# A change to a kernel

A Trainium2 kernel in Tile for eight cores. Each change is traced through the code before it is run; then its result is given, and at the end why.

## The inputs

From the reference program:

~~~python
D_MODEL = 1024
BATCH = 1
SEQ = 256
DEPTH = 1
D_MIX = D_MODEL
ATT_WIDTH = D_MIX // 2
RET_WIDTH = D_MIX - ATT_WIDTH
ATT_HEADS = 8
ATT_KV_HEADS = 2
ATT_HEAD_DIM = ATT_WIDTH // ATT_HEADS
IDX_HEADS = 4
IDX_DIM = 64
TOPK_MAX = 256
Q_BLOCK = 128
RET_HEADS = 4
RET_HEAD_DIM = RET_WIDTH // RET_HEADS
RET_CHUNK = 128
ROPE_BASE = 10000.0
N_BUCKETS = 32
MAX_DISTANCE = 128
N_EXPERTS = 32
TOP_K = 4
D_FF = D_MODEL
SWIGLU_ALPHA = 1.702
SWIGLU_LIMIT = 7.0
MOE_BLOCK = 256
LN_EPS = 1e-5
DN_ALPHA = (2 * DEPTH) ** 0.25
DN_BETA = (8 * DEPTH) ** -0.25
IN_SPLITS = (ATT_WIDTH, ATT_KV_HEADS * ATT_HEAD_DIM, ATT_KV_HEADS * ATT_HEAD_DIM,
             IDX_HEADS * IDX_DIM, IDX_DIM, IDX_HEADS,
             RET_WIDTH, RET_WIDTH, RET_WIDTH, RET_WIDTH)
D_IN = sum(IN_SPLITS)
kernel_name = "dsa_retention_hybrid_moe_deepnorm"
_drawn_inputs = setup_float32
def setup_float32(seed: int = 0) -> dict:
    key = jax.random.key(0)
    ks = jax.random.split(key, 20)
    f32 = jnp.float32
    D = D_MODEL
    nrm = lambda k, s: jax.random.normal(k, s, f32)
    col_scale = np.ones((D_IN,), np.float32)
    offs = np.concatenate([[0], np.cumsum(IN_SPLITS)])
    for j in (2, 8):
        col_scale[offs[j]:offs[j + 1]] = DN_BETA
    w_in = nrm(ks[3], (DEPTH, D, D_IN)) * D ** -0.5 * jnp.asarray(col_scale)
    return {
        "x": nrm(ks[0], (BATCH, SEQ, D)),
        "c": nrm(ks[1], (BATCH, D)),
        "rel_bias": nrm(ks[2], (N_BUCKETS, ATT_HEADS)) * 0.5,
        "w_ada": nrm(ks[4], (DEPTH, D, 6 * D)) * D ** -0.5 * 0.2,
        "b_ada": nrm(ks[5], (DEPTH, 6 * D)) * 0.01,
        "w_in": w_in,
        "ret_norm_g": 1.0 + 0.05 * nrm(ks[6], (DEPTH, RET_WIDTH)),
        "w_out": nrm(ks[7], (DEPTH, D_MIX, D)) * D_MIX ** -0.5 * DN_BETA,
        "ln1_g": 1.0 + 0.05 * nrm(ks[8], (DEPTH, D)),
        "ln1_b": 0.01 * nrm(ks[9], (DEPTH, D)),
        "w_router": nrm(ks[10], (DEPTH, D, N_EXPERTS)) * D ** -0.5,
        "b_router": 0.01 * nrm(ks[11], (DEPTH, N_EXPERTS)),
        "w_gate_up": nrm(ks[12], (DEPTH, N_EXPERTS, D, 2 * D_FF)) * D ** -0.5 * DN_BETA,
        "b_gate_up": 0.01 * nrm(ks[13], (DEPTH, N_EXPERTS, 2 * D_FF)),
        "w_down": nrm(ks[14], (DEPTH, N_EXPERTS, D_FF, D)) * D_FF ** -0.5 * DN_BETA,
        "b_down": 0.01 * nrm(ks[15], (DEPTH, N_EXPERTS, D)),
        "ln2_g": 1.0 + 0.05 * nrm(ks[16], (DEPTH, D)),
        "ln2_b": 0.01 * nrm(ks[17], (DEPTH, D)),
    }
def setup_float32(seed=0):
    import zlib
    import numpy as np
    out = dict(_drawn_inputs(seed))
    spreads = {}
    factors = {'b_ada': 4.021,
     'ret_norm_g': 4.169,
     'ln1_b': 4.172,
     'b_router': 7.644,
     'b_gate_up': 25.749,
     'b_down': 8.0,
     'ln2_b': 5.761,
     'rel_bias': 2.757}
    for name, (base, spread) in spreads.items():
        noise = np.random.default_rng([zlib.crc32(name.encode()), seed]).standard_normal(out[name].shape)
        drawn = base * np.exp(spread * noise) if base else spread * noise
        out[name] = __import__('jax').numpy.asarray(drawn.astype(out[name].dtype))
    for name, factor in factors.items():
        out[name] = (out[name] * factor).astype(out[name].dtype)
    return out
def setup_inputs():
    return {k: jnp.asarray(v).astype(jnp.bfloat16) for k, v in setup_float32(0).items()}
~~~

## The kernel

This version passes the check below.

~~~python
import math
from contextlib import ExitStack
import ml_dtypes
import numpy as np
import concourse.tile as tile
from concourse import bass, mybir
F32 = mybir.dt.float32
BF = mybir.dt.bfloat16
I32 = mybir.dt.int32
ACT = mybir.ActivationFunctionType
ALU = mybir.AluOpType
AXX = mybir.AxisListType.X
AX = ("core_a", "core_b", "hbm")
G8 = [list(range(8))]
NEG = -1.0e30
TAKEN = -3.0e38
ALPHA = 2.0 ** 0.25
EPS = 1e-5
EPS_A = EPS / (ALPHA * ALPHA)
KB = 1024
ET = mybir.EngineType
def input_shard_spec():
    return {
        "c": (None, AX),
        "w_ada": (None, AX, None),
        "w_out": (None, None, AX),
        "w_gate_up": (None, AX, None, None),
        "b_gate_up": (None, AX, None),
        "w_down": (None, AX, None, None),
        "b_down": (None, AX, None),
    }
def _bucket(n):
    n = np.maximum(n, 0)
    nf = np.maximum(n, 1).astype(np.float32)
    large = 16 + (np.log(nf / np.float32(16)) / np.float32(math.log(128 / 16)) * np.float32(16)).astype(np.int32)
    return np.where(n < 16, n, np.minimum(large, 31))
def _constants():
    bf = ml_dtypes.bfloat16
    inv = 1.0 / (10000.0 ** (np.arange(0, 128, 2, dtype=np.float32) / 128))
    ang = np.arange(256, dtype=np.float32)[None, :] * inv[:, None]
    cos, sin = np.cos(ang), np.sin(ang)
    p = np.arange(128)
    m4 = 0.25 * (p[:, None] % 32 == p[None, :] % 32)
    su = np.zeros((128, 2, 32), np.float32)
    for u in range(2):
        su[p, u, 16 * u + p % 16] = 1.0
    wide = np.concatenate([np.concatenate([cos, cos]), np.concatenate([-sin, sin])], 1)
    hot = np.zeros((32, 512), np.float32)
    k = np.arange(256)
    hot[_bucket(255 - k), k] = 1.0
    q_of = p // 32
    q4 = np.zeros((8, 128), np.float32)
    q4[:4] = q_of[None, :] == np.arange(4)[:, None]
    ind = np.zeros((8, 2, 128), np.float32)
    for e in range(4):
        ind[e, e // 2, (e % 2) * 64:(e % 2) * 64 + 64] = 1.0
    core, small = [], []
    for r in range(8):
        g = 1.0 - 2.0 ** (-5.0 - (r // 2))
        ti = (r % 2) * 128 + np.arange(128)
        tj = np.arange(256)
        d = ti[None, :] - tj[:, None]
        dec = np.where(d >= 0, np.exp(np.maximum(d, 0) * math.log(g)), 0.0) * 128.0 ** -0.5
        dec = dec.reshape(2, 128, 128).transpose(1, 0, 2).reshape(128, 256)
        sel = np.zeros((128, 240), np.float32)
        sel[16 * r + np.arange(16), 112 + np.arange(16)] = 1.0
        core.append(np.concatenate([wide, dec, sel, m4, su.reshape(128, 64)], 1))
        sg = np.zeros((8, 128), np.float32)
        sg[r] = 1.0
        small.append(np.concatenate([q4, ind.reshape(8, 256), sg], 1))
    return hot.astype(bf), np.stack(core).astype(bf), np.stack(small).astype(bf)
class _Region:
    def __init__(self, pool, start, size):
        self.pool, self.at, self.end = pool, start, start + size
    def __call__(self, name, shape, dtype):
        n = int(np.prod(shape[1:])) * (4 if dtype == F32 else 2)
        t = self.pool.tile(list(shape), dtype, name=name, offset=self.at, tag=name)
        self.at += (n + 31) // 32 * 32
        assert self.at <= self.end, (name, self.at - self.end)
        return t
def kernel(tc, ins, outs):
    nc = tc.nc
    pid = nc.partition_id()
    hot_c, core_c, small_c = _constants()
    hot_d = nc.inline_tensor(hot_c, name="hot_c")
    core_d = nc.inline_tensor(core_c, name="core_c")
    small_d = nc.inline_tensor(small_c, name="small_c")
    V, S, P, PE, SP = nc.vector, nc.scalar, nc.gpsimd, nc.tensor, nc.sync
    mm = PE.matmul
    with tc.sbuf_pool(name="sb", bufs=1) as pool, tc.psum_pool(name="ps", bufs=1) as pp, tc.tile_pool(name="dr", bufs=1, space=bass.MemoryType.DRAM) as dp:
        def at(name, shape, dtype, off):
            return pool.tile(list(shape), dtype, name=name, offset=off, tag=name)
        early = _Region(pool, 96 * KB, 32 * KB)
        mid = _Region(pool, 128 * KB, 16 * KB)
        late = _Region(pool, 144 * KB, 32 * KB)
        perm = _Region(pool, 176 * KB, 212800 - 188 * KB)
        WORK = 212800 - 12 * KB
        work = _Region(pool, WORK, 12 * KB)
        def bank(tag, shape, dtype=F32, bufs=None):
            n = {"A": 2, "B": 4, "C": 2}[tag]
            return pp.tile(list(shape), dtype, name="ps" + tag, tag=tag, bufs=n)
        order = ExitStack()
        order.enter_context(tc.manual_schedule(engines={ET.PE, ET.DVE, ET.Activation, ET.Pool, ET.SP}))
        stream = []
        def ld(out, in_, size):
            d = SP.dma_start(out=out, in_=in_)
            if len(stream) < 4:
                stream.append((d, 0))
                return
            total = size
            for o, n in reversed(stream):
                total += n
                if total > 4 * 256 * KB:
                    tc.add_manual_dep(
                        d.ins, o.ins.name,
                        mybir.DependencyInfo(mybir.DependencyClass.Sync, mybir.DependencyReason.DATA), reason="pace")
                    break
            stream.append((d, size))
        c_col = perm("c_col", [128, 1], BF)
        wada = early("wada", [128, 6144], BF)
        x_sb = mid("x_sb", [128, 2, 1024], BF)
        vrow = mid("vrow", [128, 128], BF)
        relb = late("relb", [32, 8], BF)
        hot = late("hot", [32, 512], BF)
        ld(wada[:, 0:2048], ins["w_ada"][0, :, 0:2048], 512 * KB)
        ld(c_col[:], ins["c"].rearrange("o p -> p o"), 16 * KB)
        ld(x_sb[:], ins["x"][0].rearrange("(u p) d -> p u d", p=128), 512 * KB)
        S.preload_act_table_set("natural_log_exp_and_others")
        S.dma_start(out=relb[:], in_=ins["rel_bias"][:, :])
        S.dma_start(out=hot[:], in_=hot_d[:, :])
        S.dma_start(out=vrow[16:64, :], in_=ins["b_ada"].rearrange("o (k p) -> (o k) p", p=128))
        S.dma_start(out=vrow[0:8, :], in_=ins["ln1_g"].rearrange("o (k p) -> (o k) p", p=128))
        S.dma_start(out=vrow[8:16, :], in_=ins["ln1_b"].rearrange("o (k p) -> (o k) p", p=128))
        S.dma_start(out=vrow[64:128, :], in_=ins["b_gate_up"].rearrange("o e (k p) -> (o e k) p", p=128))
        wi = early("wi", [128, 8, 324], BF)
        win = ins["w_in"][0]
        def load_cols(dst, lo, n):
            src = win[:, lo:lo + n] if isinstance(lo, int) else win[:, bass.ds(lo, n)]
            m = 4 if n > 64 else 8
            for i in range(0, 8, m):
                ld(dst[:, i:i + m, :], src[i * 128:(i + m) * 128, :].rearrange("(k p) c -> p k c", p=128), 256 * KB)
        for i in range(2):
            ld(wi[:, 4 * i:4 * i + 4, :], win[i * 512:(i + 1) * 512, 768:1092].rearrange("(k p) c -> p k c", p=128), 324 * KB)
        wqk = early("wqk", [128, 8, 128], BF)
        wtm = early("wtm", [128, 8, 196], BF)
        wqr = early("wqr", [128, 8, 128], BF)
        wkr = early("wkr", [128, 8, 128], BF)
        wgr = mid("wgr", [128, 8, 128], BF)
        kv = pid // 4
        hd = pid // 2
        half = pid % 2
        load_cols(wqk[:, :, 0:64], pid * 64, 64)
        load_cols(wqk[:, :, 64:128], kv * 64 + 512, 64)
        load_cols(wtm[:, :, 0:64], kv * 64 + 640, 64)
        load_cols(wkr[:], hd * 128 + 1604, 128)
        load_cols(wqr[:], hd * 128 + 1092, 128)
        load_cols(wtm[:, :, 68:196], hd * 128 + 2116, 128)
        load_cols(wgr[:], hd * 128 + 2628, 128)
        epack = early("epack", [128, 768], BF)
        wide, dec = epack[:, 0:512], epack[:, 512:768]
        ld(epack[:], core_d[bass.ds(pid, 1), :, 0:768].rearrange("o p f -> (o p) f"), 192 * KB)
        for i in range(2, 6):
            ld(wada[:, i * 1024:(i + 1) * 1024], ins["w_ada"][0, :, i * 1024:(i + 1) * 1024], 256 * KB)
        xs = late("xs", [128, 2, 128], BF)
        woA = late("woA", [64, 8, 128], BF)
        woR = late("woR", [128, 4, 128], BF)
        wrt = late("wrt", [128, 8, 32], BF)
        brt = late("brt", [1, 32], BF)
        ppack = perm("ppack", [128, 432], BF)
        core, m4, su = ppack[:, 0:240], ppack[:, 240:368], ppack[:, 368:432]
        small = perm("small", [8, 512], BF)
        gn_col = perm("gn_col", [128, 1], BF)
        ln2r = perm("ln2r", [4, 4, 256], BF)
        bdn = perm("bdn", [4, 1024], BF)
        ld(woA[:], ins["w_out"][0, 0:512, :].rearrange("(r p) c -> p r c", p=64), 256 * KB)
        ld(woR[:], ins["w_out"][0, 512:1024, :].rearrange("(r p) c -> p r c", p=128), 256 * KB)
        ld(wrt[:], ins["w_router"][0].rearrange("(k p) e -> p k e", p=128), 128 * KB)
        ld(ppack[:], core_d[bass.ds(pid, 1), :, 768:1200].rearrange("o p f -> (o p) f"), 112 * KB)
        ld(small[:], small_d[bass.ds(pid, 1), :, :].rearrange("o p f -> (o p) f"), 8 * KB)
        gu_off, dn_off = (0, 48, 96, 144), (32, 80, 128, 32)
        gu, dn = [None] * 4, [None] * 4
        def load_gu(e):
            gu[e] = at("gu%d" % e, [128, 8, 2048], BF, gu_off[e] * KB)
            src = ins["w_gate_up"][0, e].rearrange("(k p) f -> p k f", p=128)
            for i in range(8):
                for j in range(2):
                    ld(gu[e][:, i, j * 1024:(j + 1) * 1024], src[:, i, j * 1024:(j + 1) * 1024], 256 * KB)
        def load_dn(ea, eb):
            for e in (ea, eb):
                dn[e] = at("dn%d" % e, [128, 8, 1024], BF, dn_off[e] * KB)
            for i in range(4):
                for j in range(2):
                    for e in (ea, eb):
                        src = ins["w_down"][0, e].rearrange("(k p) f -> p k f", p=128)
                        if ea == 2 and i == 3 and j == 1:
                            continue
                        ld(dn[e][:, 4 * j:4 * j + 4, 256 * i:256 * (i + 1)], src[:, 4 * j:4 * j + 4, 256 * i:256 * (i + 1)], 256 * KB)
            if ea == 2:
                for k in (4, 6):
                    for e in (ea, eb):
                        src = ins["w_down"][0, e].rearrange("(k p) f -> p k f", p=128)
                        ld(dn[e][:, k:k + 2, 768:1024], src[:, k:k + 2, 768:1024], 128 * KB)
        load_gu(0)
        load_gu(1)
        load_dn(0, 1)
        ident = perm("ident", [128, 128], BF)
        P.memset(ident[:], 1.0)
        P.affine_select(out=ident[:], in_=ident[:], pattern=[[1, 128]], compare_op=ALU.is_equal, fill=0.0, base=0, channel_multiplier=-1)
        eps_t = perm("eps_t", [128, 3], F32)
        P.memset(eps_t[:, 0:1], EPS)
        P.memset(eps_t[:, 1:2], EPS_A)
        P.memset(eps_t[:, 2:3], 1.0)
        tab = late("tab", [128, 512], BF)
        P.memset(tab[:, 256:512], NEG)
        causal = late("causal", [128, 256], F32)
        P.memset(causal[:], 0.0)
        P.affine_select(out=causal[:, 128:256], in_=causal[:, 128:256], pattern=[[-1, 128]], compare_op=ALU.is_ge, fill=NEG, base=0, channel_multiplier=1)
        identf = late("identf", [128, 128], F32)
        P.memset(identf[:], 1.0)
        P.affine_select(out=identf[:], in_=identf[:], pattern=[[1, 128]], compare_op=ALU.is_equal, fill=0.0, base=0, channel_multiplier=-1)
        upper = late("upper", [128, 128], BF)
        P.memset(upper[:], 1.0)
        P.affine_select(out=upper[:], in_=upper[:], pattern=[[1, 128]], compare_op=ALU.is_gt, fill=0.0, base=0, channel_multiplier=-1)
        ones = late("ones", [128, 128], BF)
        P.memset(ones[:], 1.0)
        iota = perm("iota", [128, 64], F32)
        P.iota(iota[:], pattern=[[1, 64]], base=0, channel_multiplier=0, allow_small_or_imprecise_dtypes=True)
        rw = late("rw", [128, 2, 40], F32)
        P.memset(rw[:], -2.0e30)
        def rsqrt(out, var, which):
            S.activation(out=out, in_=var, func=ACT.Ln, bias=eps_t[:, which:which + 1], scale=1.0)
            S.activation(out=out, in_=out, func=ACT.Exp, scale=-0.5)
        gotM = work("gotM", [128, 8, 16], F32)
        gotF = work("gotF", [128, 8, 32], F32)
        agR = work("agR", [128, 8, 128], BF)
        agA = work("agA", [64, 8, 256], BF)
        rFw = work("rF", [128, 8, 140], F32)
        rF, rS = rFw[:, :, 0:128].bitcast(BF), rFw[:, :, 128:140]
        talk = ExitStack()
        cc = talk.enter_context(tc.collective(replica_groups=G8, shared_outs=[gotM[:], gotF[:], agR[:], agA[:], rFw[:]], sems=5))
        sems = list(cc.sems)
        def gather(dst, src, i):
            return cc.remote_dma_broadcast_einops(dst[:], src, remote_sem=sems[i], repeat="R p f -> S p R f")
        sil = perm("sil", [128, 4], F32)
        sc2 = perm("sc2", [128, 2], BF)
        S.activation(out=sil[:, 0:1], in_=c_col[:], func=ACT.Exp, scale=-1.0)
        V.tensor_scalar(out=sil[:, 0:1], in0=sil[:, 0:1], scalar1=1.0, scalar2=None, op0=ALU.add)
        V.reciprocal(out=sil[:, 1:2], in_=sil[:, 0:1])
        V.tensor_tensor(out=sil[:, 2:3], in0=sil[:, 1:2], in1=c_col[:], op=ALU.mult)
        V.tensor_copy(out=sc2[:, 0:1], in_=sil[:, 2:3])
        V.tensor_tensor(out=sc2[:, 1:2], in0=sil[:, 2:3], in1=sc2[:, 0:1], op=ALU.subtract)
        mods = perm("mods", [128, 48], F32)
        def mod_partial(lo, n, nm):
            ps = bank("C", [128, n, 2])
            for j in range(n):
                mm(ps[:, j, :], lhsT=wada[:, (lo + j) * 128:(lo + j + 1) * 128], rhs=sc2[:], start=True, stop=True)
            return ps, late("pay" + nm, [128, n], F32)
        ps, payM = mod_partial(0, 16, "a")
        V.tensor_reduce(out=payM[:], in_=ps[:], axis=AXX, op=ALU.add)
        inc = gather(gotM, payM[:], 0)
        cc.wait_inc(sems[0], inc, acquire=[gotM[:]])
        xT = []
        for b in range(2):
            t = bank("A", [128, 4, 256], BF)
            for j in range(4):
                for u in range(2):
                    PE.transpose(t[:, j, u * 128:(u + 1) * 128], x_sb[:, u, (4 * b + j) * 128:(4 * b + j + 1) * 128], ident[:])
            xT.append(t)
        V.tensor_copy(out=xs[:], in_=x_sb[:, :, bass.ds(pid * 128, 128)])
        vt = perm("vt", [128, 128], F32)
        vps = bank("C", [128, 128], BF)
        PE.transpose(vps[:], vrow[:], ident[:])
        V.tensor_copy(out=vt[:], in_=vps[:])
        g1c, b1c, bada, bgu = vt[:, 0:8], vt[:, 8:16], vt[:, 16:64], vt[:, 64:128]
        rb = late("rb", [32, 128], BF)
        V.tensor_copy(out=rb[:], in_=relb[:, bass.ds(pid, 1)].to_broadcast([32, 128]))
        ps = bank("C", [128, 512])
        mm(ps[:], lhsT=rb[:], rhs=hot[:], start=True, stop=True)
        S.copy(out=tab[:, 0:256], in_=ps[:, 0:256])
        skew = dp.tile([129 * 512], BF, name="skew")
        P.dma_start(out=skew[0:65536].rearrange("(p f) -> p f", f=512), in_=tab[:])
        P.tensor_copy(out=wtm[:, :, 64:68], in_=wi[:, :, 320:324])
        bias = []
        for u in range(2):
            n = 128 * (u + 1)
            t = late("bias%d" % u, [128, n], BF)
            o = 255 - 128 * u
            P.dma_start(out=t[:], in_=skew[o:o + 128 * 511].rearrange("(p f) -> p f", f=511)[:, 0:n])
            bias.append(t)
        P.dma_start(out=gn_col[:], in_=ins["ret_norm_g"][:, bass.ds(hd * 128, 128)].rearrange("o p -> p o"))
        P.dma_start(out=brt[:], in_=ins["b_router"][:, :])
        for j, nm in enumerate(("ln1_g", "ln1_b", "ln2_g", "ln2_b")):
            P.dma_start(out=ln2r[:, j, :], in_=ins[nm].rearrange("o (q c) -> (o q) c", q=4))
        P.dma_start(out=bdn[:], in_=ins["b_down"][0])
        pick = early("pick", [8, 8, 128], F32)
        P.memset(pick[:], 1.0)
        P.affine_select(out=pick[:], in_=pick[:], pattern=[[1, 8], [0, 128]], compare_op=ALU.is_equal, fill=0.0, base=0, channel_multiplier=-1)
        V.tensor_reduce(out=mods[:, 0:16], in_=gotM[:].rearrange("p r j -> p j r"), axis=AXX, op=ALU.add)
        V.tensor_tensor(out=mods[:, 0:16], in0=mods[:, 0:16], in1=bada[:, 0:16], op=ALU.add)
        sca = perm("sca", [128, 8], F32)
        V.tensor_scalar(out=sca[:], in0=mods[:, 8:16], scalar1=1.0, scalar2=None, op0=ALU.add)
        hT = mid("hT", [128, 8, 256], BF)
        for k in (0, 4, 1, 5, 2, 6, 3, 7):
            src = xT[k // 4][:, k % 4, :]
            if k < 4:
                V.tensor_scalar(out=hT[:, k, :], in0=src, scalar1=sca[:, k:k + 1], scalar2=mods[:, k:k + 1], op0=ALU.mult, op1=ALU.add)
            else:
                S.activation(out=hT[:, k, :], in_=src, func=ACT.Identity, scale=sca[:, k:k + 1], bias=mods[:, k:k + 1])
        def proj_t(parts, tag="B"):
            ps = bank(tag, [128, 256])
            for i, k in enumerate((0, 4, 1, 5, 2, 6, 3, 7)):
                for lo, w in parts:
                    n = w.shape[2]
                    mm(ps[lo:lo + n, :], lhsT=w[:, k, :], rhs=hT[:, k, :], start=(i == 0), stop=(i == 7), skip_group_check=True)
            return ps
        kiT = late("kiT", [128, 256], BF)
        ps = proj_t([(0, wi[:, :, 256:320]), (64, wi[:, :, 256:320])])
        S.copy(out=kiT[:], in_=ps[:])
        qiT = []
        for b in range(2):
            ps = proj_t([(0, wi[:, :, b * 128:(b + 1) * 128])])
            t = late("qiT%d" % b, [128, 256], BF)
            (V.tensor_copy if b == 0 else S.copy)(out=t[:], in_=ps[:])
            qiT.append(t)
        vtm = late("vtm", [128, 2, 64], BF)
        wcol = late("wcol", [128, 2, 4], F32)
        vps = []
        acc = [late("acc%d" % u, [128, 128 * (u + 1)], F32) for u in range(2)]
        late2 = _Region(pool, late.at, 4 * KB)
        rel = [mid("relu0", [128, 4, 128], F32), late("relu1", [128, 4, 256], F32)]
        for b in range(2):
            pj = [bank("B", [128, 384]) for _ in range(2)]
            for u in (1, 0):
                n = 128 * (u + 1)
                cols = slice(0, 256) if u else slice(256, 384)
                for j in range(2):
                    mm(pj[j][:, cols], lhsT=qiT[b][64 * j:64 * j + 64, u * 128:(u + 1) * 128], rhs=kiT[64 * j:64 * j + 64, 0:n], start=True, stop=True)
                for j in range(2):
                    S.activation(out=rel[u][:, 2 * b + j, :], in_=pj[j][:, cols], func=ACT.Relu)
            if b == 0:
                for u in range(2):
                    ps = bank("C", [128, 68])
                    for k in range(8):
                        mm(ps[:], lhsT=hT[:, k, u * 128:(u + 1) * 128], rhs=wtm[:, k, 0:68], start=(k == 0), stop=(k == 7))
                    V.tensor_copy(out=wcol[:, u, :], in_=ps[:, 64:68])
                    vps.append(ps)
            for j in (2 * b, 2 * b + 1):
                for u in (1, 0):
                    n = 128 * (u + 1)
                    V.scalar_tensor_tensor(out=acc[u][:], in0=rel[u][:, j, :], scalar=wcol[:, u, j:j + 1], in1=(causal[:, 256 - n:256] if j == 0 else acc[u][:]), op0=ALU.mult, op1=ALU.add)
        for u in range(2):
            S.copy(out=vtm[:, u, :], in_=vps[u][:, 0:64])
        m8 = [late("m8_%d" % u, [128, 8], F32) for u in range(2)]
        def select(times):
            for _ in range(times):
                for u in (1, 0):
                    V.max(out=m8[u][:], in_=acc[u][:])
                for u in (1, 0):
                    V.match_replace(out=acc[u][:], in_to_replace=m8[u][:], in_values=acc[u][:], imm_value=TAKEN)
        qT = late("qT", [64, 256], BF)
        kT = late("kT", [64, 256], BF)
        ps = proj_t([(0, wqk[:, :, 0:64]), (64, wqk[:, :, 64:128])])
        S.copy(out=qT[:], in_=ps[0:64, :])
        S.copy(out=kT[:], in_=ps[64:128, :])
        krT = late("krT", [128, 256], BF)
        qrT = late("qrT", [128, 128], BF)
        tmp = [late("rt%d" % i, [128, 256], F32) for i in range(2)]
        own = bass.ds(half * 128, 128)
        lg = [late("lg%d" % u, [128, 128 * (u + 1)], F32) for u in range(2)]
        select(3)
        for w, dst, cut, n in ((wkr, krT, slice(0, 256), 256), (wqr, qrT, own, 128)):
            pa = proj_t([(0, w[:])])
            pb = proj_t([(0, w[:, :, 64:128]), (64, w[:, :, 0:64])])
            S.copy(out=tmp[0][:, 0:n], in_=pa[:, cut])
            S.copy(out=tmp[1][:, 0:n], in_=pb[:, cut])
            P.tensor_tensor(out=tmp[0][:, 0:n], in0=tmp[0][:, 0:n], in1=wide[:, 0:256][:, cut], op=ALU.mult)
            P.tensor_tensor(out=tmp[1][:, 0:n], in0=tmp[1][:, 0:n], in1=wide[:, 256:512][:, cut], op=ALU.mult)
            P.tensor_tensor(out=dst[:], in0=tmp[0][:, 0:n], in1=tmp[1][:, 0:n], op=ALU.add)
            if n == 256:
                for u in (1, 0):
                    m = 128 * (u + 1)
                    ps = bank("C", [128, m])
                    mm(ps[:], lhsT=qT[:, u * 128:(u + 1) * 128], rhs=kT[:, 0:m], start=True, stop=True)
                    S.activation(out=lg[u][:], in_=ps[:], func=ACT.Identity, scale=0.125)
        for u in (1, 0):
            P.tensor_tensor(out=lg[u][:], in0=lg[u][:], in1=bias[u][:], op=ALU.add)
        psF, payF = mod_partial(16, 32, "f")
        select(3)
        V.tensor_reduce(out=payF[:], in_=psF[:], axis=AXX, op=ALU.add)
        incF = gather(gotF, payF[:], 1)
        vr = late("vr", [128, 2, 128], BF)
        for u in range(2):
            ps = bank("A", [128, 128])
            for k in range(8):
                mm(ps[:], lhsT=hT[:, k, u * 128:(u + 1) * 128], rhs=wtm[:, k, 68:196], start=(k == 0), stop=(k == 7))
            S.copy(out=vr[:, u, :], in_=ps[:])
        pg = proj_t([(0, wgr[:])])
        sg = late("sg", [128, 2, 128], F32)
        S.activation(out=sg[:, 0, :], in_=pg[:, own], func=ACT.Exp, scale=-1.0)
        S.activation(out=sg[:, 1, :], in_=sg[:, 0, :], func=ACT.Ln, bias=eps_t[:, 2:3], scale=1.0)
        S.activation(out=sg[:, 1, :], in_=sg[:, 1, :], func=ACT.Exp, scale=-1.0)
        sT = bank("B", [128, 2, 128])
        for j in range(2):
            mm(sT[:, j, :], lhsT=krT[:, j * 128:(j + 1) * 128], rhs=qrT[:], start=True, stop=True)
        select(2)
        sm = [late("sm%d" % u, [128, 4], F32) for u in range(2)]
        pbs = [late("pb%d" % u, [128, 128 * (u + 1)], BF) for u in range(2)]
        for u in (1, 0):
            V.tensor_scalar(out=acc[u][:], in0=acc[u][:], scalar1=-2.0e38, scalar2=NEG, op0=ALU.is_gt, op1=ALU.mult)
            V.tensor_tensor(out=lg[u][:], in0=lg[u][:], in1=acc[u][:], op=ALU.add)
            V.tensor_reduce(out=sm[u][:, 0:1], in_=lg[u][:], axis=AXX, op=ALU.max, negate=True)
            S.activation(out=lg[u][:], in_=lg[u][:], func=ACT.Exp, bias=sm[u][:, 0:1], scale=1.0, accum_out=sm[u][:, 1:2])
        att = late("att", [128, 2, 128], BF)
        V.tensor_tensor(out=att[:], in0=sT[:], in1=dec.rearrange("p (j i) -> p j i", j=2), op=ALU.mult)
        po = bank("B", [128, 128])
        for j in range(2):
            mm(po[:], lhsT=att[:, j, :], rhs=vr[:, j, :], start=(j == 0), stop=(j == 1))
        for u in (1, 0):
            V.reciprocal(out=sm[u][:, 2:3], in_=sm[u][:, 1:2])
            V.tensor_scalar(out=pbs[u][:], in0=lg[u][:], scalar1=sm[u][:, 2:3], scalar2=None, op0=ALU.mult)
        st = late("rst", [128, 6], F32)
        mv = late("rmv", [128, 4], F32)
        V.bn_stats(out=st[:], in_=po[:])
        V.bn_aggr(out=mv[:, 0:2], in_=st[:])
        payA = late("payA", [64, 256], BF)
        pTs = []
        for u in (1, 0):
            pt_ps = bank("B" if u else "C", [128, u + 1, 128], BF)
            for j in range(u + 1):
                PE.transpose(pt_ps[:, j, :], pbs[u][:, j * 128:(j + 1) * 128], ident[:])
            pT = late("pT%d" % u, [128, u + 1, 128], BF)
            S.copy(out=pT[:], in_=pt_ps[:])
            pTs.append(pT)
            if u:
                rsqrt(mv[:, 2:3], mv[:, 1:2], 0)
        nrm = late("nrm", [128, 128], BF)
        V.tensor_scalar(out=nrm[:], in0=po[:], scalar1=mv[:, 0:1], scalar2=mv[:, 2:3], op0=ALU.subtract, op1=ALU.mult)
        V.scalar_tensor_tensor(out=sg[:, 0, :], in0=sg[:, 1, :], scalar=gn_col[:], in1=pg[:, own], op0=ALU.mult, op1=ALU.mult)
        pa = bank("C", [64, 256])
        for u in (1, 0):
            for j in range(u + 1):
                mm(pa[:, u * 128:(u + 1) * 128], lhsT=vtm[:, j, :], rhs=pTs[1 - u][:, j, :], start=(j == 0), stop=(j == u))
        S.copy(out=payA[:], in_=pa[:])
        pr = bank("B", [128, 128], BF)
        PE.transpose(pr[:], nrm[:], ident[:])
        payR = late("payR", [128, 128], BF)
        V.tensor_tensor(out=payR[:], in0=pr[:], in1=sg[:, 0, :], op=ALU.mult)
        def keep_warm(n, ps=None, busy=None):
            ps = ps or bank("B", [128, 8, 64])
            for _ in range(n):
                mm(ps[:].rearrange("p a b -> p (a b)"), lhsT=ident[:], rhs=z[:, 0, 0:512] if busy is None else busy, start=True, stop=True)
        old = x_sb[:, 0, 0:512]
        incA = gather(agA, payA[:], 2)
        incR = gather(agR, payR[:], 3)
        cc.wait_inc(sems[1], incF, acquire=[gotF[:]])
        cc.wait_inc(sems[2], incA, acquire=[agA[:]])
        cc.wait_inc(sems[3], incR, acquire=[agR[:]])
        V.tensor_reduce(out=mods[:, 16:48], in_=gotF[:].rearrange("p r j -> p j r"), axis=AXX, op=ALU.add)
        V.tensor_tensor(out=mods[:, 16:48], in0=mods[:, 16:48], in1=bada[:, 16:48], op=ALU.add)
        gates = late("gates", [128, 16], F32)
        for i, lo in enumerate((16, 40)):
            V.tensor_scalar(out=gates[:, i * 8:i * 8 + 8], in0=mods[:, lo:lo + 8], scalar1=1.0, scalar2=1.0 / ALPHA, op0=ALU.add, op1=ALU.mult)
        grows = perm("grows", [8, 2, 128], F32)
        keep_warm(4, None, old)
        ps = bank("C", [8, 2, 128])
        for i in range(2):
            PE.transpose(ps[:, i, :], gates[:, i * 8:i * 8 + 8], identf[:])
        V.tensor_copy(out=grows[:], in_=ps[:])
        keep_warm(3, None, old)
        smallf = late("smallf", [8, 128], F32)
        V.tensor_copy(out=smallf[:], in_=small[:, 384:512])
        garow = late("garow", [128, 128], F32)
        ps = bank("C", [128, 128])
        mm(ps[:], lhsT=smallf[:], rhs=grows[:, 0, :], start=True, stop=True)
        V.tensor_copy(out=garow[:], in_=ps[:])
        keep_warm(3, None, old)
        acol = perm("acol", [128, 8], F32)
        bcol = perm("bcol", [128, 8], F32)
        V.tensor_scalar(out=acol[:], in0=mods[:, 32:40], scalar1=1.0, scalar2=None, op0=ALU.add)
        V.tensor_tensor(out=bcol[:], in0=acol[:], in1=b1c, op=ALU.mult)
        V.tensor_tensor(out=bcol[:], in0=bcol[:], in1=mods[:, 24:32], op=ALU.add)
        V.tensor_tensor(out=acol[:], in0=acol[:], in1=g1c, op=ALU.mult)
        ps = bank("B", [128, 2, 128])
        for u in range(2):
            for h in range(8):
                mm(ps[:, u, :], lhsT=agA[:, h, u * 128:(u + 1) * 128], rhs=woA[:, h, :], start=(h == 0), stop=False)
            for h in range(4):
                mm(ps[:, u, :], lhsT=agR[:, 2 * h + u, :], rhs=woR[:, h, :], start=False, stop=(h == 3))
        rpx = late("rpx", [128, 140], F32)
        rp = rpx[:, 0:128].bitcast(BF).rearrange("p (u f) -> p u f", u=2)
        rst = rpx[:, 128:140].rearrange("p (u s) -> p u s", u=2)
        rt = tmp[0][:].rearrange("p (u f) -> p u f", u=2)
        for u in range(2):
            V.tensor_tensor(out=rt[:, u, :], in0=ps[:, u, :], in1=garow[:], op=ALU.mult)
            V.tensor_tensor(out=rp[:, u, :], in0=rt[:, u, :], in1=xs[:, u, :], op=ALU.add)
            V.bn_stats(out=rst[:, u, :], in_=rp[:, u, :])
        inc = gather(rFw, rpx[:], 4)
        lnr = perm("lnr", [128, 2, 256], BF)
        ln1r = late("ln1r", [128, 2, 256], BF)
        for i in range(2):
            ps = bank("B", [128, 2, 256])
            for j in range(2):
                mm(ps[:, j, :], lhsT=small[0:4, 0:128], rhs=ln2r[:, 2 * i + j, :], start=True, stop=True)
            S.copy(out=(ln1r, lnr)[i][:], in_=ps[:])
        mid2 = _Region(pool, 128 * KB, 16 * KB)
        gfb0 = mid2("gfb0", [128, 1024], F32)
        for n in range(2):
            ps = bank("A", [128, 4, 128])
            for k in range(4):
                mm(ps[:, k, :], lhsT=pick[:, 4 * n + k, :], rhs=grows[:, 1, :], start=True, stop=True)
            S.copy(out=gfb0[:, n * 512:(n + 1) * 512], in_=ps[:].rearrange("p k f -> p (k f)"))
        cc.wait_inc(sems[4], inc, acquire=[rFw[:]])
        talk.close()
        for e in range(4):
            P.tensor_scalar(out=vt[:, 72 + 16 * e:80 + 16 * e], in0=vt[:, 72 + 16 * e:80 + 16 * e], scalar1=1.0, scalar2=None, op0=ALU.add)
        z = perm("z", [128, 2, 1024], BF)
        h2T = mid2("h2T", [128, 8, 256], BF)
        zT = [bank("A", [128, 4, 256], BF) for _ in range(2)]
        mvs = []
        for u in range(2):
            mv = late("lmv%d" % u, [128, 4], F32)
            V.bn_aggr(out=mv[:, 0:2], in_=rS[:, :, 6 * u:6 * u + 6])
            rsqrt(mv[:, 2:3], mv[:, 1:2], 1)
            mvs.append(mv)
            if u == 1:
                V.tensor_scalar(out=mv[:, 3:4], in0=mv[:, 0:1], scalar1=mv[:, 2:3], scalar2=-1.0, op0=ALU.mult, op1=ALU.mult)
                S.activation(out=z[:, 1, 0:512].rearrange("p (r f) -> p r f", r=4), in_=rF[:, 0:4, 128:256], func=ACT.Identity, scale=mv[:, 2:3], bias=mv[:, 3:4])
        mv = mvs[0]
        V.tensor_scalar(out=z[:, 0, :].rearrange("p (r f) -> p r f", r=8), in0=rF[:, :, 0:128], scalar1=mv[:, 0:1], scalar2=mv[:, 2:3], op0=ALU.subtract, op1=ALU.mult)
        mv = mvs[1]
        V.tensor_scalar(out=z[:, 1, 512:1024].rearrange("p (r f) -> p r f", r=4), in0=rF[:, 4:8, 128:256], scalar1=mv[:, 0:1], scalar2=mv[:, 2:3], op0=ALU.subtract, op1=ALU.mult)
        keep_warm(6, None, agR[:, 0:4, :].rearrange("p r f -> p (r f)"))
        for u in range(2):
            for k in range(8):
                PE.transpose(zT[k // 4][:, k % 4, u * 128:(u + 1) * 128], z[:, u, k * 128:(k + 1) * 128], ident[:])
        for k in (0, 4, 1, 5, 2, 6, 3, 7):
            src = zT[k // 4][:, k % 4, :]
            if k < 4:
                V.tensor_scalar(out=h2T[:, k, :], in0=src, scalar1=acol[:, k:k + 1], scalar2=bcol[:, k:k + 1], op0=ALU.mult, op1=ALU.add)
            else:
                S.activation(out=h2T[:, k, :], in_=src, func=ACT.Identity, scale=acol[:, k:k + 1], bias=bcol[:, k:k + 1])
        sel = late2("sel", [128, 2, 32], BF)
        gate = late2("gate", [128, 2, 32], F32)
        rl = late2("rl", [128, 2, 32], F32)
        r8 = late2("r8", [128, 2, 8], F32)
        rz = late2("rz", [128, 3, 2], F32)
        lps = bank("C", [128, 2, 32])
        for u in range(2):
            for i, k in enumerate((0, 4, 1, 5, 2, 6, 3, 7)):
                mm(lps[:, u, :], lhsT=h2T[:, k, u * 128:(u + 1) * 128], rhs=wrt[:, k, :], start=(i == 0), stop=False)
            mm(lps[:, u, :], lhsT=ones[0:1, :], rhs=brt[:], start=False, stop=True)
        V.tensor_copy(out=rw[:, :, 0:32], in_=lps[:])
        x1 = perm("x1", [128, 256], F32)
        px = bank("B", [128, 256])
        for b in range(8):
            q, u = b // 2, b % 2
            mm(px[:], lhsT=core[:, 112 - 16 * b:240 - 16 * b], rhs=z[:, u, q * 256:(q + 1) * 256], start=(b == 0), stop=(b == 7))
        for u in range(2):
            V.max(out=r8[:, u, :], in_=rw[:, u, 0:32])
        V.tensor_scalar(out=rz[:, 0, :], in0=r8[:, :, 0], scalar1=-1.0, scalar2=None, op0=ALU.mult)
        for u in range(2):
            S.activation(out=rl[:, u, :], in_=rw[:, u, 0:32], func=ACT.Exp, bias=rz[:, 0, u:u + 1], scale=1.0)
        S.copy(out=x1[:], in_=px[:])
        P.tensor_tensor(out=x1[:], in0=x1[:], in1=ln1r[:, 0, :], op=ALU.mult)
        P.tensor_tensor(out=x1[:], in0=x1[:], in1=ln1r[:, 1, :], op=ALU.add)
        V.memset(r8[:, :, 4:8], -2.0e30)
        for u in range(2):
            V.match_replace(out=rw[:, u, :], in_to_replace=r8[:, u, :], in_values=rw[:, u, :], imm_value=TAKEN)
        V.tensor_scalar(out=sel[:], in0=rw[:, :, 0:32], scalar1=-2.0e38, scalar2=None, op0=ALU.is_lt)
        pos_ps = bank("C", [128, 2, 32])
        mm(pos_ps[:, 0, :], lhsT=upper[:], rhs=sel[:, 0, :], start=True, stop=True)
        mm(pos_ps[:, 1, :], lhsT=upper[:], rhs=sel[:, 1, :], start=True, stop=False)
        mm(pos_ps[:, 1, :], lhsT=ones[:], rhs=sel[:, 0, :], start=False, stop=True)
        mine = bass.ds(pid * 4, 4)
        place = perm("place", [128, 2, 4], F32)
        mg = perm("mg", [128, 2, 4], F32)
        V.tensor_scalar(out=place[:], in0=sel[:, :, mine], scalar1=-4096.0, scalar2=4096.0, op0=ALU.mult, op1=ALU.add)
        V.tensor_tensor(out=place[:], in0=place[:], in1=pos_ps[:, :, mine], op=ALU.add)
        cnt_ps = bank("C", [128, 32])
        for u in range(2):
            mm(cnt_ps[:], lhsT=ones[:], rhs=sel[:, u, :], start=(u == 0), stop=(u == 1))
        keep_warm(3)
        oh = late2("oh", [128, 2, 4, 64], BF)
        ohg = late2("ohg", [128, 2, 4, 64], BF)
        for u in range(2):
            V.tensor_tensor(out=oh[:, u], in0=iota[:].unsqueeze(1).to_broadcast([128, 4, 64]), in1=place[:, u, :].unsqueeze(2).to_broadcast([128, 4, 64]), op=ALU.is_equal)
        V.tensor_tensor(out=gate[:], in0=rl[:], in1=sel[:], op=ALU.mult)
        most = perm("most", [1, 1], I32)
        V.tensor_reduce(out=most[:], in_=cnt_ps[0:1, mine], axis=AXX, op=ALU.max)
        V.tensor_reduce(out=rz[:, 1, :], in_=gate[:], axis=AXX, op=ALU.add)
        V.reciprocal(out=rz[:, 2, :], in_=rz[:, 1, :])
        V.tensor_tensor(out=mg[:], in0=gate[:, :, mine], in1=rz[:, 2, :].unsqueeze(2).to_broadcast([128, 2, 4]), op=ALU.mult)
        for u in range(2):
            P.tensor_tensor(out=ohg[:, u], in0=oh[:, u], in1=mg[:, u, :].unsqueeze(2).to_broadcast([128, 4, 64]), op=ALU.mult)
        xg = perm("xg", [128, 8, 256], BF)
        def gather_tokens(pr, tag, engines):
            cols = slice(128 * pr, 128 * pr + 128)
            for b in range(2):
                ps = bank(tag, [128, 4, 128])
                for j in range(4):
                    for u in range(2):
                        mm(ps[:, j, :], lhsT=z[:, u, (4 * b + j) * 128:(4 * b + j + 1) * 128], rhs=oh[:, u, 2 * pr:2 * pr + 2, :].rearrange("p e s -> p (e s)"), start=(u == 0), stop=(u == 1))
                for j in range(4):
                    k = 4 * b + j
                    if engines[b] is V:
                        V.tensor_scalar(out=xg[:, k, cols], in0=ps[:, j, :], scalar1=acol[:, k:k + 1], scalar2=bcol[:, k:k + 1], op0=ALU.mult, op1=ALU.add)
                    else:
                        S.activation(out=xg[:, k, cols], in_=ps[:, j, :], func=ACT.Identity, scale=acol[:, k:k + 1], bias=bcol[:, k:k + 1])
        gather_tokens(0, "B", (V, S))
        busiest = nc.values_load(most[0:1, 0:1], (ET.PE, ET.DVE, ET.Activation, ET.Pool), min_val=0, max_val=256)
        pt = perm("pt", [128, 2, 2, 128], BF)
        ps = bank("C", [128, 2, 2, 128], BF)
        for pr in range(2):
            for u in range(2):
                PE.transpose(ps[:, pr, u, :], ohg[:, u, 2 * pr:2 * pr + 2, :].rearrange("p e s -> p (e s)"), ident[:])
        V.tensor_copy(out=pt[:], in_=ps[:])
        S.preload_act_table_set("sigmoid_and_others")
        load_gu(2)
        load_gu(3)
        load_dn(2, 3)
        def hidden_mm(e):
            gp = bank("B", [128, 8, 64])
            up = bank("B", [128, 8, 64])
            for k in range(8):
                for t, lo in ((gp, 0), (up, 8)):
                    for f in range(8):
                        mm(t[:, f, :], lhsT=gu[e][:, k, (lo + f) * 128:(lo + f + 1) * 128], rhs=xg[:, k, e * 64:(e + 1) * 64], start=(k == 0 and f == 0), stop=(k == 7), skip_group_check=True)
            return gp, up
        def hidden_act(h, e, gp, up, ac=None):
            w = [pool.tile([128, 8, 64], BF, name="w%d" % i, tag="w%d" % i, offset=WORK + i * 2 * KB, bufs=2) for i in range(3)]
            ac = ac or pool.tile([128, 8, 64], BF, name="ac", tag="ac%d" % h, offset=WORK + (6 + h) * KB)
            bg = bgu[:, e * 16:e * 16 + 8].unsqueeze(2).to_broadcast([128, 8, 64])
            bu = bgu[:, e * 16 + 8:e * 16 + 16].unsqueeze(2).to_broadcast([128, 8, 64])
            V.tensor_tensor(out=w[0][:], in0=gp[:], in1=bg, op=ALU.add)
            V.tensor_scalar(out=w[0][:], in0=w[0][:], scalar1=7.0, scalar2=None, op0=ALU.min)
            S.activation(out=w[1][:], in_=w[0][:], func=ACT.Sigmoid, scale=1.702)
            V.tensor_tensor(out=w[2][:], in0=up[:], in1=bu, op=ALU.add)
            V.tensor_scalar(out=w[2][:], in0=w[2][:], scalar1=8.0, scalar2=-6.0, op0=ALU.min, op1=ALU.max)
            V.tensor_tensor(out=w[0][:], in0=w[0][:], in1=w[1][:], op=ALU.mult)
            V.tensor_tensor(out=ac[:], in0=w[0][:], in1=w[2][:], op=ALU.mult)
            return ac
        def hidden(e, h, ac=None):
            return hidden_act(h, e, *hidden_mm(e), ac)
        def down_half(yp, pr, acts, lo, n, half):
            if half == 0 and pr == 0:
                mm(yp, lhsT=small[0:4, 128 + pr * 128:128 + (pr + 1) * 128], rhs=bdn[:, lo:lo + n], start=True, stop=False, skip_group_check=True)
            for k in range(4 * half, 4 * half + 4):
                for h in range(2):
                    mm(yp[h * 64:(h + 1) * 64, :], lhsT=acts[h][:, k, :], rhs=dn[2 * pr + h][:, k, lo:lo + n], start=False, stop=(k == 7), skip_group_check=True)
        def down(yp, pr, acts, lo, n):
            for half in range(2):
                down_half(yp, pr, acts, lo, n, half)
        y0 = at("y0", [128, 1024], BF, WORK + 8 * KB)
        y1 = at("y1", [128, 1024], BF, WORK + 10 * KB)
        acts = [hidden(0, 0)]
        tail = _Region(pool, 0, 32 * KB)
        zero = tail("zero", [4, 128], BF)
        P.memset(zero[:], 0.0)
        gfb = tail("gfb", [128, 1024], F32)
        gather_tokens(1, "A", (S, S))
        hid1 = hidden_mm(1)
        cps = [[bank(t, [128, 512]) for t in "AC"] for _ in range(2)]
        for n in range(2):
            for u in range(2):
                mm(cps[n][u][:], lhsT=zero[:], rhs=bdn[:, n * 512:(n + 1) * 512], start=True, stop=False, skip_group_check=True)
        spare = [bank("B", [128, 8, 64]) for _ in range(2)]
        P.tensor_copy(out=gfb[:], in_=gfb0[:])
        m4f = tail("m4f", [128, 128], F32)
        P.tensor_copy(out=m4f[:], in_=m4)
        idf = tail("idf", [128, 128], F32)
        P.tensor_copy(out=idf[:], in_=ident[:])
        spill = _Region(pool, 48 * KB, 32 * KB)
        pk = spill("pk", [128, 2, 4], F32)
        oho = spill("oho", [128, 2, 64], BF)
        ohgo = spill("ohgo", [128, 2, 64], BF)
        pto = spill("pto", [64, 2, 128], BF)
        xo = spill("xo", [128, 8, 64], BF)
        gwo = spill("gwo", [128, 8, 512], BF)
        dwo = spill("dwo", [128, 8, 256], BF)
        aco = spill("aco", [128, 8, 64], BF)
        wo3 = [spill("wo%d" % i, [128, 64], F32) for i in range(3)]
        yo = spill("yo", [64, 256], BF)
        def spill_pass(i):
            flat = [t[:].rearrange("p a b -> p (a b)") for t in spare]
            V.tensor_scalar(out=pk[:], in0=place[:], scalar1=-64.0 * i, scalar2=None, op0=ALU.add)
            for e in range(4):
                for u in range(2):
                    V.tensor_scalar(out=oho[:, u, :], in0=iota[:], scalar1=pk[:, u, e:e + 1], scalar2=None, op0=ALU.is_equal)
                    V.tensor_scalar(out=ohgo[:, u, :], in0=oho[:, u, :], scalar1=mg[:, u, e:e + 1], scalar2=None, op0=ALU.mult)
                ps = spare[0]
                for k in range(8):
                    for u in range(2):
                        mm(ps[:, k, :], lhsT=z[:, u, k * 128:(k + 1) * 128], rhs=oho[:, u, :], start=(u == 0), stop=(u == 1))
                for k in range(8):
                    V.tensor_scalar(out=xo[:, k, :], in0=ps[:, k, :], scalar1=acol[:, k:k + 1], scalar2=bcol[:, k:k + 1], op0=ALU.mult, op1=ALU.add)
                ps = flat[1][0:64, 0:256].rearrange("p (u t) -> p u t", u=2)
                for u in range(2):
                    mm(ps[:, u, :], lhsT=ohgo[:, u, :], rhs=ident[:], start=True, stop=True)
                V.tensor_copy(out=pto[:], in_=ps)
                src = ins["w_gate_up"][0, e].rearrange("(k p) f -> p k f", p=128)
                for f in range(4):
                    P.dma_start(out=gwo[:, :, 0:256], in_=src[:, :, f * 256:(f + 1) * 256])
                    P.dma_start(out=gwo[:, :, 256:512], in_=src[:, :, 1024 + f * 256:1024 + (f + 1) * 256])
                    ps = spare[f % 2]
                    for j in range(4):
                        for k in range(8):
                            mm(ps[:, j, :], lhsT=gwo[:, k, j * 128:(j + 1) * 128], rhs=xo[:, k, :], start=(k == 0), stop=(k == 7))
                    for j in range(2):
                        fb = 2 * f + j
                        V.tensor_scalar(out=wo3[0][:], in0=ps[:, j, :], scalar1=bgu[:, e * 16 + fb:e * 16 + fb + 1], scalar2=7.0, op0=ALU.add, op1=ALU.min)
                        S.activation(out=wo3[1][:], in_=wo3[0][:], func=ACT.Sigmoid, scale=1.702)
                        V.tensor_scalar(out=wo3[2][:], in0=ps[:, 2 + j, :], scalar1=bgu[:, e * 16 + 8 + fb:e * 16 + 9 + fb], scalar2=8.0, op0=ALU.add, op1=ALU.min)
                        V.tensor_scalar(out=wo3[2][:], in0=wo3[2][:], scalar1=-6.0, scalar2=None, op0=ALU.max)
                        V.tensor_tensor(out=wo3[0][:], in0=wo3[0][:], in1=wo3[1][:], op=ALU.mult)
                        V.tensor_tensor(out=aco[:, fb, :], in0=wo3[0][:], in1=wo3[2][:], op=ALU.mult)
                src = ins["w_down"][0, e].rearrange("(k p) f -> p k f", p=128)
                for q in range(4):
                    lo = 256 * q
                    P.dma_start(out=dwo[:], in_=src[:, :, lo:lo + 256])
                    ps = flat[q % 2][0:64, 0:256]
                    mm(ps, lhsT=small[0:4, 128 + 64 * e:192 + 64 * e], rhs=bdn[:, lo:lo + 256], start=True, stop=False)
                    for k in range(8):
                        mm(ps, lhsT=aco[:, k, :], rhs=dwo[:, k, :], start=False, stop=(k == 7))
                    V.tensor_tensor(out=yo[:], in0=ps, in1=gfb[0:64, lo:lo + 256], op=ALU.mult)
                    for u in range(2):
                        mm(cps[q % 2][u][:, q // 2 * 256:q // 2 * 256 + 256], lhsT=pto[:, u, :], rhs=yo[:], start=False, stop=False, skip_group_check=True)
        with tc.If(busiest > 64, preferred_fallthrough_block=False):
            spill_pass(1)
            with tc.If(busiest > 128, preferred_fallthrough_block=False):
                spill_pass(2)
                with tc.If(busiest > 192, preferred_fallthrough_block=False):
                    spill_pass(3)
            keep_warm(2, spare[0])
        acts.append(hidden_act(1, 1, *hid1))
        act2 = hidden(2, 0, tail("ac2", [128, 8, 64], BF))
        for n in range(2):
            yp = bank("B", [128, 512])
            down(yp[:], 0, acts, n * 512, 512)
            V.tensor_tensor(out=y0[:, n * 512:(n + 1) * 512], in0=yp[:], in1=gfb0[:, n * 512:(n + 1) * 512], op=ALU.mult)
        acts = [act2]
        for n in range(2):
            for u in range(2):
                mm(cps[n][u][:], lhsT=pt[:, 0, u, :], rhs=y0[:].rearrange("p (a n c) -> p n a c", a=2, n=2)[:, n], start=False, stop=False, skip_group_check=True)
        ypb = [bank("B", [128, 512]) for _ in range(2)]
        def down_bias(n):
            mm(ypb[n][:], lhsT=small[0:4, 256:384], rhs=bdn[:].rearrange("p (a n c) -> p n a c", a=2, n=2)[:, n], start=True, stop=False, skip_group_check=True)
        for n in range(2):
            down_bias(n)
        hid3 = hidden_mm(3)
        acts.append(hidden_act(1, 3, *hid3))
        warm = bank("B", [128, 8, 64])
        keep_warm(4, warm)
        S.preload_act_table_set("natural_log_exp_and_others")
        ysb = tail("ysb", [128, 4, 2, 256], BF)
        ra = tail("ra", [128, 4, 2, 256], BF)
        fin = tail("fin", [128, 4, 2, 256], BF)
        talk = ExitStack()
        cc = talk.enter_context(tc.collective(replica_groups=G8, shared_outs=[ra[:], fin[:]], sems=8))
        sems = list(cc.sems)
        incs = {}
        def combine_and_send(q):
            lo = 256 * q
            part = slice(q // 2 * 256, q // 2 * 256 + 256)
            for u in range(2):
                mm(cps[q % 2][u][:, part], lhsT=pt[:, 1, u, :], rhs=y1[:, lo:lo + 256], start=False, stop=(q >= 2), skip_group_check=True)
            V.tensor_copy(out=ysb[:, q, 0, :], in_=cps[q % 2][0][:, part])
            S.copy(out=ysb[:, q, 1, :], in_=cps[q % 2][1][:, part])
            for j in ((), (), (2, 0, 1), (3,))[q]:
                incs[j] = cc.remote_dma_broadcast_einops(
                    ra[:, j].rearrange("p u c -> p (u c)"), ysb[:, j].rearrange("p u c -> p (u c)"),
                    remote_sem=sems[j], rearrange="R (S a) c -> S (R a) c")
            keep_warm((0, 2, 2, 0)[q], warm)
        yps = {}
        for q in range(5):
            lo = 256 * q
            if q < 4:
                yps[q] = ypb[q % 2][:, q // 2 * 256:q // 2 * 256 + 256]
                down_half(yps[q], 1, acts, lo, 256, 0)
            if q > 0:
                combine_and_send(q - 1)
            if q < 4:
                down_half(yps[q], 1, acts, lo, 256, 1)
                V.tensor_tensor(out=y1[:, lo:lo + 256], in0=yps[q], in1=gfb[:, lo:lo + 256], op=ALU.mult)
        r2 = bank("B", [128, 256])
        mm(r2[:], lhsT=idf[:], rhs=x1[:], start=True, stop=False, skip_group_check=True)
        for q in range(4):
            if q == 3:
                keep_warm(2, warm)
            cc.wait_inc(sems[q], incs[q], acquire=[ra[:, q]])
            for u in range(2):
                mm(r2[32 * q:32 * q + 32, :], lhsT=su[:, 32 * u:32 * u + 32], rhs=ra[:, q, u, :], start=False, stop=(u == 1), skip_group_check=True)
        keep_warm(3, warm)
        st = tail("fst", [128, 6], F32)
        mv = tail("fmv", [128, 2], F32)
        V.bn_stats(out=st[:], in_=r2[:])
        V.bn_aggr(out=mv[:], in_=st[:])
        V.scalar_tensor_tensor(out=mv[:, 1:2], in0=mv[:, 0:1], scalar=mv[:, 0:1], in1=mv[:, 1:2], op0=ALU.mult, op1=ALU.add)
        ps = bank("B", [128, 2])
        mm(ps[:], lhsT=m4f[:], rhs=mv[:], start=True, stop=True)
        fs = tail("fs", [128, 4], F32)
        V.tensor_copy(out=fs[:, 0:2], in_=ps[:])
        V.scalar_tensor_tensor(out=fs[:, 2:3], in0=fs[:, 0:1], scalar=fs[:, 0:1], in1=fs[:, 1:2], op0=ALU.mult, op1=ALU.subtract)
        S.activation(out=fs[:, 3:4], in_=fs[:, 2:3], func=ACT.Ln, bias=eps_t[:, 1:2], scale=-1.0)
        S.activation(out=fs[:, 3:4], in_=fs[:, 3:4], func=ACT.Exp, scale=-0.5)
        nm = tail("nm", [128, 256], F32)
        V.scalar_tensor_tensor(out=nm[:], in0=r2[:], scalar=fs[:, 0:1], in1=lnr[:, 0, :], op0=ALU.subtract, op1=ALU.mult)
        ob = tail("ob", [128, 256], BF)
        V.scalar_tensor_tensor(out=ob[:], in0=nm[:], scalar=fs[:, 3:4], in1=lnr[:, 1, :], op0=ALU.mult, op1=ALU.add)
        incs = [cc.remote_dma_broadcast_einops(
            fin[:, q].rearrange("p u c -> p (u c)"), ob[32 * q:32 * q + 32, :],
            remote_sem=sems[4 + q], repeat="R (b a) c -> S (R a) (b c)", sizes={"b": 2}) for q in range(4)]
        for q in range(4):
            cc.wait_inc(sems[4 + q], incs[q], acquire=[fin[:, q]])
            (SP, S)[q % 2].dma_start(out=outs[0][0][:, q * 256:(q + 1) * 256].rearrange("(u p) c -> p u c", p=128), in_=fin[:, q])
        talk.close()
        order.close()
~~~

## The check

Each version is built for the chip and then run in the instruction-level simulator with its race detector on. The run must end, and the outputs must be finite and agree with the reference within bounds. A version can fail by a data race, a semaphore race, a deadlock, NaN or inf, wrong values, a read of memory that it has not written, or a refusal by the build. The simulator fills memory that was never written with NaN and refuses most reads of bytes that still belong to an earlier tile. Tile gives a tile its slot at its first write; tiles of one tag take their slots in the order in which the code first writes them, while other ready work may be reordered; a deadlock over slots is found when the kernel is built.

## Change 1, to the kernel above

~~~diff
--- before.py
+++ after.py
@@ -4,6 +4,7 @@
 import numpy as np
 import concourse.tile as tile
 from concourse import bass, mybir
+from concourse.replica_groups import get_hbm_peer
 F32 = mybir.dt.float32
 BF = mybir.dt.bfloat16
 I32 = mybir.dt.int32
@@ -236,8 +237,9 @@
         agA = work("agA", [64, 8, 256], BF)
         rFw = work("rF", [128, 8, 140], F32)
         rF, rS = rFw[:, :, 0:128].bitcast(BF), rFw[:, :, 128:140]
+        pairb = at("pairb", [128, 512], BF, 48 * KB)
         talk = ExitStack()
-        cc = talk.enter_context(tc.collective(replica_groups=G8, shared_outs=[gotM[:], gotF[:], agR[:], agA[:], rFw[:]], sems=5))
+        cc = talk.enter_context(tc.collective(replica_groups=G8, shared_outs=[gotM[:], gotF[:], agR[:], agA[:], rFw[:], pairb[:]], sems=6))
         sems = list(cc.sems)
         def gather(dst, src, i):
             return cc.remote_dma_broadcast_einops(dst[:], src, remote_sem=sems[i], repeat="R p f -> S p R f")
@@ -388,6 +390,12 @@
         select(3)
         V.tensor_reduce(out=payF[:], in_=psF[:], axis=AXX, op=ALU.add)
         incF = gather(gotF, payF[:], 1)
+        for arm in tc.SwitchCoreId([ET.Pool], n=128):
+            peer = get_hbm_peer(arm.pa)
+            cc.remote_dma(pairb[:], hT[:, 0:2, :].rearrange("p a b -> p (a b)"), remote_sem=sems[5], pid=peer.peer_pid, routing_id=peer.peer_routing_id, dma_engine_mask=peer.peer_dma_mask)
+        cc.wait_inc(sems[5], 16, acquire=[pairb[:]])
+        pairc = mid("pairc", [128, 64], BF)
+        V.tensor_copy(out=pairc[:], in_=pairb[:, 0:64])
         vr = late("vr", [128, 2, 128], BF)
         for u in range(2):
             ps = bank("A", [128, 128])
~~~

### Trace

1. The diff, in order.
 - The import adds `get_hbm_peer`.
 - `pairb = at("pairb", [128, 512], BF, 48 * KB)` names a tile at a fixed SBUF offset. It takes 512 × 2 = 1024 bytes per partition, 49152 to 50176.
 - The first collective gains `pairb[:]` in `shared_outs`, and `sems` goes from 5 to 6.
 - After the `gotF` gather, a switch on Pool sends `hT[:, 0:2, :]` to the peer's `pairb` on `sems[5]`. A wait for 16 acquires `pairb`, and DVE copies 64 columns into the new `mid` tile `pairc`.

2. Shapes and operands. `hT[:, 0:2, :]` is 2 × 256 = 512 BF elements, and `pairb` is 512 BF elements, so the transfer matches. `pairc` is [128, 64] BF, read from `pairb[:, 0:64]`; the copy goes SBUF to SBUF on DVE, which is legal. The DMA touches no PSUM. Shapes close.

3. Who writes the source? The `hT` loop writes k = 0 and k = 1 with `V.tensor_scalar`, since k < 4 goes to V. Both come before the send in the code, and Tile tracks that read after write. Closed.

4. Space in `mid` (16384 bytes): `x_sb` 4096, `vrow` 256, `wgr` 2048, `hT` 4096, `relu0` 2048, which is 12544. `pairc` adds 128, giving 12672, so the region's assert holds. `dn2` later covers 128 to 144 KB, but it is written after the last access to `pairc` in code order. Closed.

5. Semaphores. Indices 0 to 4 serve `gotM`, `gotF`, `agA`, `agR` and `rFw`; index 5 is new and within `sems=6`. One send arrives per core and the wait is for 16. The Trainium skill (DMA: Bandwidth & Descriptors) says only the full 16 means all data landed. No other increment uses `sems[5]`. Whether the peer lookup is right in each arm rests on lines not printed. No fault is shown here.

6. Who else owns bytes 49152 to 50176? `gu_off` is (0, 48, 96, 144), so `gu[1]` is `at("gu1", [128, 8, 2048], BF, 48 * KB)`, with 8 × 2048 × 2 = 32768 bytes, 48 KB to 80 KB. `pairb` lies on `gu1[:, 0, 0:512]`, the first quarter of the k = 0 row. The names and tags differ, but the addresses are fixed and overlap.

7. Are the lifetimes disjoint, as with `spill`, which also starts at 48 KB? `load_gu(0)`, `load_gu(1)`, `load_dn(0, 1)` run before the `pairb` line, so SP writes `gu1` in 16 pieces first in code order. The last reads are in `hid1 = hidden_mm(1)`, much later: for k = 0, f = 0 the weights are `gu[1][:, 0, 0:128]`, inside the overlap. `spill` tiles are first written after `hid1`, so their overlap is harmless. `pairb` is first written between the load of `gu1` and its reads. The lifetimes therefore cross.

8. What must `pairb` wait for? It gets its space at its first write, whether counted at the collective's opening or at the send. That space belongs to `gu1`, which is released only after all its accessors, among them the PE reads in `hidden_mm(1)`.

9. Can PE reach `hidden_mm(1)` without `pairb`? `manual_schedule` fixes the order of PE, DVE, Activation, Pool and SP. On DVE, `V.tensor_copy(out=pairc[:], in_=pairb[:, 0:64])` comes before `select(2)`, the `acc` masking, `att`, `z`, `oh` and the `xg` evacuations. `hidden_mm(1)` reads `xg[:, k, 64:128]`, written by `gather_tokens(0, ...)` from `oh`, which DVE writes after that copy. So: `pairb` write waits for the release of `gu1`; the release waits for `hidden_mm(1)`; that waits for `xg` and `oh`; those wait for the DVE copy; the copy waits for `pairb`. The cycle closes on every core.

10. Could it instead surface as a read of bytes held by another tile, with `pairb` overwriting `gu1`? That would need `pairb` to take the space while `gu1` still has pending readers. Release after all accessors prevents it, so the slot cycle is met earlier, while the build orders instructions and allocates slots.

11. Weighing. Shapes, space and semaphore count close. The crossing of `pairb` with live `gu1` is certain on every schedule. The forecast is a deadlock over slots found in the build; a refused stale read is the less likely form.

Verdict before the run: it deadlocks (chance of passing: 3 in 100).

### Result

The version deadlocked.

~~~text
concourse.bass_interp.DeadlockException: Deadlock detected!
Tile pairb_250 (needed by I-252, InstRemoteDMABroadcastHostgenTriggerAnt from kernel.py::242) is waiting for a slot of tag 'pairb' (without tag= or offset=, a tile's tag is its name) of pool 'sb' (bufs=1); live tiles on the bytes of that tag's free slots: gu1_184.
If tiles on the same bytes must be live at the same time, give one of them other bytes, for example with offset= or a larger ring window.
Core 0, ins I-253, InstRegisterAlu from kernel.py::242 deadlocked waiting for instruction I-252, InstRemoteDMABroadcastHostgenTriggerAnt from kernel.py::242 to start in instruction I-253
Core 0, ins I-282, InstRemoteDMABroadcastHostgenTriggerAnt from kernel.py::245 deadlocked waiting for instruction I-252, InstRemoteDMABroadcastHostgenTriggerAnt from kernel.py::242 to complete in instruction I-282
Core 0, ins I-282, InstRemoteDMABroadcastHostgenTriggerAnt from kernel.py::245 deadlocked waiting for instruction I-253, InstRegisterAlu from kernel.py::242 to start in instruction I-282
Core 0, ins I-283, InstRemoteWaitInc from kernel.py::263 deadlocked waiting for instruction I-282, InstRemoteDMABroadcastHostgenTriggerAnt from kernel.py::245 to complete in instruction I-283
Core 0, ins I-283, InstRemoteWaitInc from kernel.py::263 deadlocked waiting for instruction I-252, InstRemoteDMABroadcastHostgenTriggerAnt from kernel.py::242 to start in instruction I-283
Core 0, ins I-313, InstDMACopy from kernel.py::283 deadlocked waiting for instruction I-283, InstRemoteWaitInc from kernel.py::263 to start in instruction I-313
Core 0, ins I-314, InstTensorCopy from kernel.py::284 deadlocked waiting for instruction I-313, InstDMACopy from kernel.py::283 to start in instruction I-314
Core 0, ins I-316, InstDMACopy from kernel.py::290 deadlocked waiting for instruction I-313, InstDMACopy from kernel.py::283 to complete in instruction I-316
[cut]
~~~

## Trying a fix

Steps 6 to 9 found this fault. Tile `pairb_250` waits on live `gu1_184`, already at I-252, the collective's opening (line 242), the first of step 8's two places. I-282 and I-283 only queue behind it. `pairb` needs bytes free then, such as unused ones of `mid`.

~~~diff
--- before.py
+++ after.py
@@ -238,5 +238,5 @@
         rFw = work("rF", [128, 8, 140], F32)
         rF, rS = rFw[:, :, 0:128].bitcast(BF), rFw[:, :, 128:140]
-        pairb = at("pairb", [128, 512], BF, 48 * KB)
+        pairb = at("pairb", [128, 512], BF, 142 * KB)
         talk = ExitStack()
         cc = talk.enter_context(tc.collective(replica_groups=G8, shared_outs=[gotM[:], gotF[:], agR[:], agA[:], rFw[:], pairb[:]], sems=6))
~~~

At 142 KB `pairb` takes bytes 14336 to 15360 of `mid`, above the 12672 that `mid` hands out and above `mid2`'s 8192. Only `dn2` meets it, first written after `talk.close()`, so no earlier tile blocks the opening. The remaining risk is what the deadlock hid: the count of 16 for the peer send, its ordering inside the switch arms, and the later reuse of `hT`. Passing looks more likely than not. Chance of passing: 80 in 100.

The patched version passed the check.

The run confirms that with `pairb` at 142 KB the deadlock over slots is gone and that nothing it hid fails the check; the patched version was not run on a chip. The patch cures the fault for the check and keeps the send, the wait and the copy. It gives up only 1024 spare bytes of `mid`, which that region's assert does not count. Other bytes of `mid` above 12672 would also serve.

## Why change 1 failed

The rule is that a tile needs its bytes free at its first write, and a tile in `shared_outs` needs them at the collective's opening. The message shows this. `gu1` is freed only after the matmuls of `hidden_mm(1)`, and those need `hT` and `z`, which rest on the `gotM` gather of the same collective.

Before the change, no tile in `shared_outs` lay on `gu1`, and the `spill` tiles at 48 KB are first written after `hidden_mm(1)`.

On a chip. The build stops while the instructions are being ordered, so no program exists and nothing reaches a chip.

The trace in hindsight. The overlap of steps 6 and 7 with the release rule of step 8 decided it. Step 8 left open "whether counted at the collective's opening or at the send"; the message settles it as the opening. The cycle therefore already closes through the `gotM` gather, and step 9's path through the `pairc` copy follows from the code but is a later link.

Step 5's "No other increment uses `sems[5]`" holds for the first collective, which it speaks of. The second collective also uses `sems[4 + q]`, but there `sems` has been rebuilt from that collective's own `cc.sems`. Step 5's peer lookup rested on lines not printed; the patched version keeps it and passes. Step 10's doubt is settled: the build stopped over the slot.

To carry over. When a tile at a fixed offset is added to a collective's `shared_outs`, compare its bytes with every other fixed-offset tile whose life spans the opening of that collective, and check whether that tile's last user, reader or writer, depends on the collective or queues behind its opening.
